# A change to a kernel

A Trainium2 kernel in Tile. Each change is traced through the code before it is run; then its result is given, and at the end why.

## The inputs

From the reference program:

~~~python
D_MODEL = 1024
BATCH = 1
SEQ = 512
DEPTH = 2
DEC_BATCH = 8
DEC_SEQ = 4
PAST_LEN = 2048
PAGE_SIZE = 128
N_META = 16
N_A_LAYERS = DEPTH // 2
N_B_LAYERS = DEPTH - N_A_LAYERS
RW_HEAD = 64
RW_HEADS = D_MODEL // RW_HEAD
RW_DECAY_LORA = 64
RW_A_LORA = 64
RW_GATE_LORA = 128
GN_EPS = 64e-5
MLA_HEADS = D_MODEL // 128
QK_NOPE = 128
QK_ROPE = 64
V_HEAD = 128
KV_RANK = D_MODEL // 4
Q_RANK = 3 * D_MODEL // 8
ROPE_BASE = 10000.0
Q_BLOCK = 128
ATTN_SCALE = (QK_NOPE + QK_ROPE) ** -0.5
D_FF = 4 * D_MODEL
NORM_EPS = 1e-6
kernel_name = 'rwkv7_mla_yoco_decode_step'
~~~

The reference program's inputs, by name, type and shape:

~~~text
x_prompt: float32 [1, 512, 1024]
x_sample: float32 [8, 4, 1024]
state_wkv: float32 [1, 8, 16, 64, 64]
state_shift: float32 [1, 8, 1024]
cache_latent: float32 [160, 128, 256]
cache_krope: float32 [160, 128, 64]
page_table: int32 [8, 16]
meta_tokens: float32 [16, 1024]
rw_mu: float32 [1, 6, 1024]
rw_wr: float32 [1, 1024, 1024]
rw_wk: float32 [1, 1024, 1024]
rw_wv: float32 [1, 1024, 1024]
rw_wo: float32 [1, 1024, 1024]
rw_w0: float32 [1, 1024]
rw_w1: float32 [1, 1024, 64]
rw_w2: float32 [1, 64, 1024]
rw_a0: float32 [1, 1024]
rw_a1: float32 [1, 1024, 64]
rw_a2: float32 [1, 64, 1024]
rw_g1: float32 [1, 1024, 128]
rw_g2: float32 [1, 128, 1024]
rw_kk: float32 [1, 1024]
rw_ka: float32 [1, 1024]
rw_rk: float32 [1, 16, 64]
rw_lnx_g: float32 [1, 1024]
rw_lnx_b: float32 [1, 1024]
norm_mix: float32 [2, 1024]
norm_ffn: float32 [2, 1024]
ffn_up: float32 [2, 1024, 4096]
ffn_down: float32 [2, 4096, 1024]
kv_norm: float32 [1024]
w_dkv: float32 [1024, 256]
lat_norm: float32 [256]
w_kr: float32 [1024, 64]
w_uk: float32 [256, 8, 128]
w_uv: float32 [256, 8, 128]
w_dq: float32 [1, 1024, 384]
q_norm: float32 [1, 384]
w_uq: float32 [1, 384, 8, 192]
w_o_mla: float32 [1, 1024, 1024]
norm_final: float32 [1024]
~~~

## The kernel

This version passes the check below. Parts that the changes do not touch are left out, as marked.

~~~python
import math
from contextlib import ExitStack, contextmanager
import numpy as np
import concourse.bass as bass
import concourse.tile as tile
from concourse import mybir
F32 = mybir.dt.float32
F32R = mybir.dt.float32r
I32 = mybir.dt.int32
BF16 = mybir.dt.bfloat16
AF = mybir.ActivationFunctionType
ALU = mybir.AluOpType
AX = mybir.AxisListType
PSUM = bass.MemoryType.PSUM
DRAM = bass.MemoryType.DRAM
D = 1024
KT = 8
NMETA = 16
SEQ = 512
TP = SEQ + NMETA
DB = 8
DT = 4
TS = DB * DT
T = TP + TS
TH = T // 2
TA = 256
TPAD = 576
NCH = 9
C = 64
H = 16
NP = 8
# ... lines 32 to 34 left out
NH = 8
RANK = 256
QR = 384
# ... lines 38 to 52 left out
def _consts():
# ... lines 54 to 63 left out
    one = np.concatenate([strict, incl], 1)
    c["mask"] = np.concatenate([one, one], 0)
    seq = np.where(s < 16, 0, 1 + (s - 16) // 4)
    same = (seq[:, None] == seq[None, :]) & (s[:, None] < 48) & (s[None, :] < 48)
    one = np.concatenate([strict * same, incl * same], 1)
    c["maskt"] = np.concatenate([one, one], 0).astype(np.float32)
    sm = (seq[:, None] == np.arange(9)[None, :]) & (s[:, None] < 48)
# ... lines 71 to 110 left out
CW = _o
def lay_out(a):
    f = np.float32
    r = {}
    xt = np.concatenate([a["meta_tokens"], a["x_prompt"][0], a["x_sample"].reshape(TS, D)], 0)
    r["x"] = np.ascontiguousarray(xt.T.reshape(KT, 128, T).transpose(1, 0, 2))
    r["shift"] = np.ascontiguousarray(a["state_shift"][0].T.reshape(KT, 128, DB).transpose(1, 0, 2))
    r["const"] = np.ascontiguousarray(np.concatenate([CONSTS[n] for n in CONSTS], 1).astype(f))
    vec = [a["rw_mu"][0][m] for m in range(6)] + [a["rw_w0"][0], a["rw_a0"][0], a["rw_kk"][0], a["rw_ka"][0],
           a["rw_rk"][0].reshape(-1), a["rw_lnx_g"][0], a["rw_lnx_b"][0], a["norm_mix"][0], a["norm_mix"][1],
           a["norm_ffn"][0], a["norm_ffn"][1], a["kv_norm"], a["norm_final"]]
    r["vec"] = np.ascontiguousarray(np.concatenate([_fm(v) for v in vec], 1))
# ... lines 123 to 138 left out
    nope = pad(_wchunks(uq[:, :, :128].reshape(QR, 1024), 256))
    rop = pad(_wchunks(uq[:, :, 128:].reshape(QR, 512), 256))
# ... lines 141 to 150 left out
    st = a["state_wkv"][0].reshape(DB, NP, 2, 64, 64)
    r["state"] = np.ascontiguousarray(st.transpose(2, 4, 1, 0, 3)).reshape(128, NP, DB, 64)
# ... lines 153 to 160 left out
    lt = cl.reshape(npg, 64, 2, 2, 128).transpose(0, 4, 3, 2, 1).reshape(npg, 128, 256)
    kt = ck.reshape(npg, 64, 2, 64).transpose(0, 2, 3, 1).reshape(npg, 128, 64)
    r["latT"] = np.ascontiguousarray(np.concatenate([lt, kt], 2))
    r["latN"] = np.ascontiguousarray(cl.reshape(npg * 64, 2 * RANK))
    pt = a["page_table"]
    r["pt"] = np.ascontiguousarray(pt.reshape(1, -1))
    r["ptr"] = np.ascontiguousarray(np.repeat(pt.reshape(DB * NPAGE // 2, 2), 64, axis=1).T)
# ... lines 168 to 170 left out
OUT_SHAPES = {
    "o_shift": (128, KT, 9),
    "o_wkvp": (128, NP, 64),
    "o_wkvs": (128, NP, DB, 64),
# ... lines 175 to 178 left out
class Kern:
# ... lines 180 to 182 left out
    ORDER = ["B0 P R C0 P D-1 A1 P E0 P"] * NP
    def __init__(self, tc, I, O):
        self.tc, self.nc, self.I, self.O = tc, tc.nc, I, O
# ... lines 186 to 190 left out
        self.dr = P(name="dr", bufs=1, space=DRAM)
        self.xp = P(name="xp", bufs=1)
        self.wq, self.wi, self.pumps = [], 0, []
        r8 = lambda i: list(range(i, i + 8))
        up, dn = [r8(32), r8(40), r8(56), r8(72)], [r8(48), r8(64), r8(80), r8(88)]
        e = self.EARLY
        early = sum((up[q] + dn[q] for q in range(e)), [])
        late = up[e] + sum((up[q] + dn[q - 1] for q in range(e + 1, 4)), []) + dn[3]
        wo1 = list(range(28, 32))
# ... lines 200 to 210 stand in the diff
        self.npage = I["latT"].shape[0]
    def a(self, name, shape=None, dt=F32):
        return self.ap_.tile(shape or [128, self.wide], dt, tag="a", name=name)
    def b(self, name, shape):
        return self.bq_.tile(shape, F32, tag="b", name=name, bufs=self.nb)
    def s(self, name):
        return self.ap_.tile([128, 2, 64], F32, tag="s", name=name, bufs=self.NS)
# ... lines 218 to 222 left out
    def q(self, st, name, shape):
        return self.a(name, shape) if st else self.ring("r", name, shape, NP)
    def xr(self, name, shape):
        return self.ring("x", name, shape, 2 * KT)
    def pt(self, p, name, shape=None):
        return self.a(name, shape)
    def keep(self, name, shape=None):
        return self.xp.tile(shape or [128, T], F32, tag="keep", name=name, bufs=KT)
# ... lines 231 to 237 left out
    def mm(self, n=TH):
        t = self.ps.tile([128, 1024], F32, tag="mm", name="mm", bufs=2)
        return t.rearrange("p (h n) -> p h n", n=512)[:, :, :n]
    def sm(self):
        return self.ps.tile([128, 512], F32, tag="sm", name="sm", bufs=4)
    def prefetch(self, keep=None):
# ... lines 244 to 248 left out
        nc.sync.dma_start(raw, self.I["wall"][self.wseq[i]])
        tile = keep or (lambda n: self.wp.tile([128, 1024], F32R, tag=n, name=f"{n}{i}"))
        hi, lo = tile("whi"), tile("wlo")
        nc.scalar.copy(hi, raw)
        nc.vector.tensor_sub(lo, raw, hi.bitcast(F32))
        self.wq.append((hi, lo))
    def next_w(self, width=128, used=1024):
        while not self.wq:
            self.prefetch()
        hi, lo = self.wq.pop(0)
        self.prefetch()
        return tuple(t[:, :used].rearrange("p (k m) -> p k m", m=width) for t in (hi, lo))
    def mm3(self, v, w, xs, off, n, first=True, last=True):
        nc = self.nc
        wh, wl = w
        for k, (xh, xl) in enumerate(xs):
            for e, (wt, xt) in enumerate(((wh, xh), (wh, xl), (wl, xh))):
                for h in range(2):
                    nc.tensor.matmul(v[:, h, :], wt[:, k, :], xt[:, off + h * n: off + (h + 1) * n],
                                     start=(first and k == 0 and e == 0), stop=(last and k == len(xs) - 1 and e == 2))
    def pmul(self, out, a, b):
        self.nc.gpsimd.tensor_mul(out, a, b)
    def mmk(self, v, w, xs):
        wh, wl = w
        for k, (xh, xl) in enumerate(xs):
            for e, (wt, xt) in enumerate(((wh, xh), (wh, xl), (wl, xh))):
# ... lines 275 to 278 left out
    def vec(self, name, k):
        i = VI[name] * KT + k
        return self.vecs[:, i:i + 1]
    def vecall(self, name):
        return self.vecs[:, VI[name] * KT:(VI[name] + 1) * KT]
    def low(self):
        tc = self.tc
        @contextmanager
        def lane():
            old = tc.cur_priority
            tc.cur_priority = self.lane
            yield
# ... lines 291 to 293 left out
    def pump(self, n):
        while n > 0 and self.pumps:
            try:
                next(self.pumps[0])
# ... lines 298 to 300 left out
    def split(self, hi, lo, src, gain=None):
        nc = self.nc
        if gain is None:
            nc.scalar.copy(hi, src)
            nc.vector.tensor_sub(lo, src, hi.bitcast(F32))
        else:
            nc.scalar.activation(hi, src, AF.Copy, scale=gain)
            nc.vector.scalar_tensor_tensor(lo, src, gain, hi.bitcast(F32), ALU.mult, ALU.subtract)
# ... lines 309 to 312 left out
    def setup(self):
        nc, cp, I = self.nc, self.cp, self.I
        nc.scalar.preload_act_table_set("natural_log_exp_and_others")
        self.vecs = cp.tile([128, len(VECS) * KT], F32, name="vecs")
        self.cst = cp.tile([128, CW], F32, name="cst")
        self.xin = [self.keep(f"xin{k}") for k in range(KT)]
        nc.scalar.dma_start(self.cst[:, 0:128], I["const"][:, 0:128])
        nc.scalar.dma_start(self.vecs, I["vec"])
        for k in range(KT):
            nc.sync.dma_start(self.xin[k][:, 0:TA], I["x"][:, k, 0:TA])
        for k in range(KT):
            nc.sync.dma_start(self.xin[k][:, TA:T], I["x"][:, k, TA:T])
        nc.scalar.dma_start(self.cst[:, 128:], I["const"][:, 128:])
        self.k = {n: self.cst[:, o:o + w] for n, (o, w) in COFF.items()}
# ... lines 327 to 331 left out
        nc.vector.tensor_scalar_mul(self.neg[:, 0:KT], self.vecall("w0"), -1.0)
        nc.vector.tensor_scalar_mul(self.neg[:, KT:2 * KT], self.vecall("a0"), -1.0)
        nc.vector.tensor_scalar(self.neg[:, 2 * KT:], self.vecall("ka"), -1.0, 1.0, ALU.mult, ALU.add)
    def rwkv(self):
        nc, tc, I, O, dr = self.nc, self.tc, self.I, self.O, self.dr
        cst = self.k
        ident = cst["ident"]
# ... lines 339 to 345 stand in the diff
        VF_D = dr.tile([NP, 128, T], F32, name="VF_D")
        BV_D = dr.tile([NP, 128, T], F32, name="BV_D")
        A_D = dr.tile([2, 2, 4, 8, 64, 64], F32, name="A_D")
        At_D = dr.tile([2, 8, 64, 64], F32, name="At_D")
        X_D = [dr.tile([2, 2, 4, 8, 32, 32], F32, name=f"X_D{i}") for i in range(2)]
        XT_D = [dr.tile([2, 4, 8, 32, 32], F32, name=f"XT_D{i}") for i in range(2)]
        X16_D = dr.tile([3, 2, 8, 16, 16], F32, name="X16_D")
        LE = self.cp.tile([128, NP, 17], F32, name="LE")
# ... lines 354 to 360 left out
        shf = self.a("shf", [128, KT, DB])
        nc.scalar.dma_start(shf, I["shift"])
        def pair(name, k):
            return tuple(self.rp.tile([128, T], F32R, tag="x", name=f"{name}{i}{k}", bufs=2 * KT) for i in "hl")
        def mix(m, k, a=0, b=T, t=None):
            t = self.a(f"mx{m}_{k}") if t is None else t
            nc.vector.scalar_tensor_tensor(t[:, a:b], xx[k][:, a:b], self.vec(f"mu{m}", k), xn[k][:, a:b], ALU.mult, ALU.add)
            return t
        def mixs(m, k, hl, a=0, b=T):
            t = mix(m, k, a, b, None if m == 3 else self.ring("r", f"mx{m}{k}", [128, TPAD], NP))
            self.split(hl[0][:, a:b], hl[1][:, a:b], t[:, a:b])
        xv = [pair("xv", k) for k in range(KT)]
        V = [self.a(f"V{p}") for p in range(NP)]
        spans = (slice(0, TA), slice(TA, T))
        for s in spans:
            q = self.sm()
            n = s.stop - s.start
            for k in range(KT):
# ... lines 379 to 383 left out
                nc.tensor.matmul(q[:, :n], cst["ones"], sq[:, s], start=(k == 0), stop=(k == KT - 1))
# ... lines 385 to 389 left out
        wv = [tuple(t.rearrange("p (k m) -> p k m", m=512) for t in self.wq.pop(0)) for i in range(4)]
        def values(acc, w, k, i):
            xh, xl = xv[k]
            s = spans[i]
            for p in range(4):
                for e, (wt, xt) in enumerate(((w[0], xh), (w[0], xl), (w[1], xh))):
                    nc.tensor.matmul(acc[p][i], wt[:, k % 2, 128 * p:128 * p + 128], xt[:, s], start=(k == 0 and e == 0), stop=(k == KT - 1 and e == 2))
        def accs():
            acc = []
            for p in range(2):
                t = self.ps.tile([128, 1024], F32, tag="mm", name="mm", bufs=2)
                acc.append((t[:, 0:TA], t[:, 512:512 + T - TA]))
            return acc + [(self.sm()[:, :TA], self.sm()[:, :T - TA]) for p in range(2)]
        def leave(acc, half, i):
            for p in range(4):
                (nc.scalar.copy if p % 2 else nc.vector.tensor_copy)(V[4 * half + p][:, spans[i]], acc[p][i])
        acc = accs()
        for i, s in enumerate(spans):
            a, b = s.start, s.stop
            for k in range(KT):
                xk, d = xn[k], xx[k]
                nc.vector.scalar_tensor_tensor(xk[:, s], xk[:, s], self.vec("mix0", k), rstd[:, s], ALU.mult, ALU.mult)
# ... lines 412 to 416 left out
                else:
                    nc.gpsimd.tensor_sub(d[:, TP:T:DT], shf[:, k, :], xk[:, TP:T:DT])
                    nc.scalar.copy(sho[:, k, :], xk[:, TP - 1:T:DT])
                mixs(3, k, xv[k], a, b)
                values(acc, wv[k // 2], k, i)
            leave(acc, 0, i)
        for i in range(2):
            t = self.b(f"l1_{i}", [128, 4, 256])
            nc.sync.dma_start(t.rearrange("p k n -> p (k n)"), I["lora1"][i])
# ... lines 426 to 429 left out
        for j in range(4):
            w = self.next_w(512)
            for k in (2 * j, 2 * j + 1):
                t = self.b(f"lm{k}", [128, 2, T])
                lm.append((mix(1, k, t=self.ring("r", f"lw{k}", [128, TPAD], NP)), mix(4, k, t=t[:, 0]), mix(5, k, t=t[:, 1])))
# ... lines 435 to 442 left out
        for k in range(KT):
# ... lines 444 to 446 left out
            for h in range(2):
                hs = slice(h * TH, (h + 1) * TH)
# ... lines 449 to 455 left out
        nc.scalar.activation(hv(hg), vg, AF.Exp, scale=-1.0)
        nc.scalar.activation(hg[:, :T], hg[:, :T], AF.Ln, bias=1.0)
        nc.scalar.activation(hg[:, :T], hg[:, :T], AF.Exp, scale=-1.0)
        def v_out(p):
# ... lines 460 to 463 left out
            for w0, wn in ((0, 4), (4, 4), (8, 2)):
# ... lines 465 to 472 left out
                qv = q.rearrange("p (w n) -> p w n", n=128)
# ... lines 474 to 478 left out
        xr, xk = [], []
        for k in range(KT):
            xr.append(pair("xr", k))
            mixs(0, k, xr[k])
            v_out(k)
        for k in range(KT):
            xk.append((self.xp.tile([128, T], F32R, tag="keep", name=f"xkh{k}", bufs=KT), self.a(f"xkl{k}", dt=F32R)))
            mixs(2, k, (xk[k][0], xk[k][1][:, :T]))
        def inverse(st):
# ... lines 488 to 491 left out
            src = A_D[st].rearrange("q r c s t -> (q r c) s t")
            for i in range(2):
                for b in range(2):
                    nc.sync.dma_start(N[i][64 * b:64 * b + 64], src[:, 32 * b + 16 * i:32 * b + 16 * i + 16, 32 * b:32 * b + 32])
            yield
            for j in range(31):
# ... lines 498 to 500 left out
                nc.vector.tensor_mul(tmp, X[:, 0:j + 1, j:j + 1].to_broadcast([128, j + 1, n]), nr.to_broadcast([128, j + 1, n]))
                nc.vector.tensor_sub(X[:, 0:j + 1, j + 1:32], X[:, 0:j + 1, j + 1:32], tmp)
                yield
# ... lines 504 to 507 left out
            yield
        def inverse_tail():
# ... lines 510 to 515 left out
            for i in range(3):
                o = slice(16 * i, 16 * i + 16)
                nc.sync.dma_start(N[o], At_D.rearrange("q p s t -> (q p) s t")[:, o, o])
            yield
            for j in range(15):
                n = 15 - j
                tmp = self.a("itmp")[0:48, :(j + 1) * n].rearrange("p (a b) -> p a b", b=n)
                nc.vector.tensor_mul(tmp, X[:, 0:j + 1, j:j + 1].to_broadcast([48, j + 1, n]), N[:, j:j + 1, j + 1:16].to_broadcast([48, j + 1, n]))
                nc.vector.tensor_sub(X[:, 0:j + 1, j + 1:16], X[:, 0:j + 1, j + 1:16], tmp)
                yield
# ... lines 526 to 530 left out
            yield
        G = [dict() for _ in range(NP)]
        rr = [None] * NP
        def sigm(rows, lw2, bias, out_bias, t):
            z = self.mm()
            for h in range(2):
                nc.tensor.matmul(z[:, h, :], lw2[rows], hw[rows, h * TH:(h + 1) * TH], start=True, stop=True)
            nc.scalar.activation(hv(t), z, AF.Exp, scale=-1.0, bias=bias)
# ... lines 539 to 542 left out
        def stage_a(p):
            g = G[p]
            lw2 = self.ring("lw", f"lw{p}", [128, 128], 2, self.ap_)
            nc.sync.dma_start(lw2, I["lora2"][p])
            lw, L = self.a("lw"), self.a("L")
            sigm(halves[0], lw2, self.neg[:, p:p + 1], self.eps[:, 2:3], lw)
            g["av"] = av = sigm(halves[1], lw2, self.neg[:, KT + p:KT + p + 1], 0.0, self.a("av"))
            nc.vector.tensor_tensor_scan(L, cst["d0"], lw, 0.0, ALU.mult, ALU.add)
            nc.gpsimd.tensor_sub(lw, L, lw)
            g["lam"] = lam = self.a("lam")
            nc.scalar.activation(lam, L, AF.Exp, scale=-1.0)
            nc.scalar.activation(L, L, AF.Exp)
            nc.scalar.activation(lw, lw, AF.Exp, scale=-1.0)
            g["ilam"], g["lamp"] = L, lw
            nc.gpsimd.tensor_copy(LE[:, p, 0:8], lam[:, 63:512:64])
            nc.gpsimd.tensor_copy(LE[:, p, 8:17], lam[:, TP - 1:T:DT])
            g["fac"] = fac = self.pt(p, "fac")
            nc.vector.tensor_scalar(fac, av, self.vec("ka", p), self.neg[:, 2 * KT + p:2 * KT + p + 1], ALU.mult, ALU.add)
        def stage_r(p):
            w = self.next_w()
            v = self.mm()
            self.mm3(v, w, xr, 0, TH)
            rr[p] = r = self.ring("r", f"r{p}", [128, TPAD], NP)
            nc.gpsimd.memset(r[:, T:], 0.0)
# ... lines 567 to 574 stand in the diff
            g["kkr"], g["ks"] = kkr, ks = self.ring("r", f"kkr{p}", [128, TPAD], NP), self.a("ks")
            nc.gpsimd.memset(kkr[:, T:], 0.0)
            nc.gpsimd.memset(ks[:, T:], 0.0)
            nc.scalar.activation(hv(kkr), kv, AF.Copy, scale=self.vec("kk", p))
            nc.vector.tensor_mul(hv(ks), kv, hv(g["fac"]))
            g["sq"] = sq = g["fac"]
            nc.scalar.square(sq[:, :T], kkr[:, :T])
        def headsum(src):
            z = self.mm()
            self.mmf(z, cst["bd"], src, TH)
            return z
        def stage_c1(p):
            g = G[p]
            z = headsum(g["sq"])
            nrm = self.pt(p, "nrm")
            nc.scalar.activation(hv(nrm), z, AF.Ln)
# ... lines 591 to 596 stand in the diff
            g["QR"] = QR = self.b(f"QR{p}", [128, NCH, 2, 64])
            nc.vector.tensor_mul(QR[:, :, 0, :], c9(kkr), c9(g["lamp"]))
            nc.vector.tensor_mul(av, av, kkr)
            il = c9(g["ilam"])
            for h2, hs in enumerate(halves):
                nc.vector.tensor_mul(AK[hs, :, h2, :], c9(av)[hs], il[hs])
                self.pmul(AK[hs, :, 1 - h2, :], c9(ks)[hs], il[hs])
            nc.vector.tensor_mul(QR[:, :, 1, :], c9(rs), c9(g["lam"]))
            nc.sync.dma_start(R_D[:, :, p, :].rearrange("c k t -> k c t"), QR[:, :, 1, :])
            nc.vector.scalar_tensor_tensor(rs[:, :T], rs[:, :T], self.vec("rk", p), ks[:, :T], ALU.mult, ALU.mult)
            vv = g["av"]
            nc.sync.dma_start(vv[:, :T], VF_D[p])
            z = headsum(rs)
# ... lines 610 to 620 stand in the diff
                    for h2, hs in enumerate(halves):
# ... lines 622 to 646 stand in the diff
        ch, gate = [[None] * 9, [None] * 9], {}
        def merge(st):
            if st:
                TT[st] = ts = [self.ring("r", f"TT1{i}", [128, 8, 64], NP) for i in range(4)]
            else:
                bt = [self.b(f"TT0{i}", [128, 2, 8, 64]) for i in range(2)]
                TT[st] = ts = [bt[i // 2][:, i % 2] for i in range(4)]
            n12 = [self.q(st, f"n12_{st}{i}", [128, 2, 8, 32]) for i in range(2)]
# ... lines 655 to 657 left out
            for i in range(2):
                for par in range(2):
                    o = 64 * par
                    nc.sync.dma_start(ac(n12[i][o:o + 32]), rc(A_D[st, par, 2 * i:2 * i + 2, :, 0:32, 32:64]))
                    nc.sync.dma_start(ac(xt[i][o:o + 32]), rc(XT_D[st][par, 2 * i:2 * i + 2]))
            for i in range(4):
                for o in (0, 64):
                    nc.gpsimd.memset(ts[i][o + 32:o + 64, :, 0:32], 0.0)
                    for b in range(2):
                        bs = slice(32 * b, 32 * b + 32)
                        nc.sync.dma_start(ts[i][o + 32 * b:o + 32 * b + 32, :, bs], X_D[st][b, o // 64, i].rearrange("c s t -> s c t"))
            yield
            for i in range(2):
                n, x = ac(n12[i]), ac(xt[i])
                z = self.sm()
# ... lines 673 to 678 left out
                yield
                y = self.sm()
# ... lines 681 to 683 left out
                                         start=True, stop=True)
                for r in range(2):
                    for o in (0, 64):
                        nc.vector.tensor_copy(ts[2 * i + r][o:o + 32, :, 32:64], y[o:o + 32, 256 * r:256 * r + 256].rearrange("p (a b) -> p a b", b=32))
                yield
        def pk(q, n):
            return q[:, 0:64 * n].rearrange("p (a n) -> p a n", n=64)
        def load_chunk(st, c):
# ... lines 692 to 708 stand in the diff
            nc.sync.dma_start(d["R"], R_D[c, :, ps, :])
        def together(*gens):
            gens = list(gens)
            while gens:
                for t in list(gens):
                    for _ in range(t[1]):
                        try:
                            next(t[0])
                        except StopIteration:
                            gens.remove(t)
                            break
        def solve(W, V, T_of, prs):
            n = len(prs)
            heads = [(i, pr, par) for i, pr in enumerate(prs) for par in range(2)]
# ... lines 723 to 729 stand in the diff
            q = self.sm()
            for i, pr, par in heads:
                nc.tensor.matmul(q[halves[par], i * 64:i * 64 + 64], T_of(pr)[halves[par]], rb[halves[par], i, :], start=True, stop=True)
            nc.vector.tensor_scalar_mul(V[halves[0], vs, 0, :], pk(q, n)[halves[0]], -1.0)
            nc.scalar.mul(V[halves[1], vs, 1, :], pk(q, n)[halves[1]], -1.0)
            yield
            return heads, vs
        def chunk(st, c, hf):
            d = ch[st][c]
            W, V, AK, R = (d[k] for k in ("W", "V", "AK", "R"))
            Sp = d["S"][hf]
            heads, vs = yield from solve(W, V, lambda pr: TT[st][pr][:, c, :], [2 * hf, 2 * hf + 1])
            q = self.sm()
            for i, pr, par in heads:
                nc.tensor.matmul(q[halves[par], i * 64:i * 64 + 64], AK[:, 2 * pr + par, :], V[:, pr, par, :], start=True, stop=True)
            SL = self.s("SL")
            p0 = 4 * st + 2 * hf
            self.pmul(SL, Sp, LE[:, p0:p0 + 2, c:c + 1].to_broadcast([128, 2, 64]))
            nxt = ch[st][c + 1]
            if c < 7:
                for par in range(2):
                    hs = halves[par]
                    nc.vector.tensor_add(nxt["V"][hs, vs, par, :], pk(q, 2)[hs], SL[hs])
            nxt["S"][hf] = self.s("Sp")
            nc.vector.tensor_add(nxt["S"][hf], pk(q, 2), SL)
            yield
# ... lines 756 to 762 stand in the diff
            yield
        def chunks(st):
            load_chunk(st, 0)
            load_chunk(st, 1)
            d = ch[st][0]
            for hf in range(2):
                d["S"][hf] = self.s("Sp")
                nc.gpsimd.memset(d["S"][hf], 0.0)
            for par in range(2):
                nc.gpsimd.memset(d["V"][halves[par], :, par, :], 0.0)
            yield
            for c in range(8):
                if c % 4 == 0:
                    for p, t in zip((4 * st, 4 * st + 2), self.f2(f"Of{st}_{c}", [128, 2, TA if c == 0 else T - TA], F32)):
                        Of[p, 64 * c] = t
                live = [chunk(st, c, 0), chunk(st, c, 1)]
                while live:
                    for g in list(live):
                        try:
                            next(g)
                        except StopIteration:
                            live.remove(g)
                    yield
                if c + 2 < 9:
                    load_chunk(st, c + 2)
# ... lines 788 to 801 stand in the diff
            W, V, AK, R, Sp = (d[k] for k in ("W", "V", "AK", "R", "S"))
# ... lines 803 to 815 stand in the diff
            yield
            q = self.sm()
            qv = q[:, 0:128].rearrange("p (a m t) -> p a m t", m=2, t=NMETA)
            for pr, par in heads:
                hs = halves[par]
# ... lines 821 to 828 stand in the diff
            while live:
                for g in list(live):
                    try:
                        next(g)
                    except StopIteration:
                        live.remove(g)
                yield
            q = self.sm()
# ... lines 837 to 843 stand in the diff
            yield
        def states(st):
            d = ch[st][8]
            V, AK, Sp = d["V"], d["AK"], d["S"]
            for pr in range(4):
                p = 4 * st + pr
                qa, qb = self.sm(), self.sm()
                s0 = self.a("s0", [128, DB, 64])
                nc.sync.dma_start(s0, I["state"][:, p])
                for par in range(2):
                    hs = halves[par]
                    uvm = self.a("uvm", [128, 9, 64])
                    self.pmul(uvm, V[:, pr, par:par + 1, :].to_broadcast([128, 9, 64]), cst["seqm"].unsqueeze(2).to_broadcast([128, 9, 64]))
                    um = uvm.rearrange("p a b -> p (a b)")
                    nc.tensor.matmul(qb[hs, 0:512], AK[:, 2 * pr + par, :], um[:, 64:576], start=True, stop=True)
                    nc.tensor.matmul(qa[hs, 0:64], AK[:, 2 * pr + par, :], um[:, 0:64], start=True, stop=True)
                Sn = self.a("Sn", [128, 9, 64])
                nc.vector.tensor_add(Sn[:, 0, :], qa[:, 0:64], Sp[pr // 2][:, pr % 2, :])
                nc.vector.tensor_add(Sn[:, 1:9, :], qb.rearrange("p (b n) -> p b n", n=64), s0)
                self.pmul(Sn, Sn, LE[:, p, 8:17].unsqueeze(2).to_broadcast([128, 9, 64]))
                nc.gpsimd.dma_start(O["o_wkvp"][:, p, :], Sn[:, 0, :])
                nc.gpsimd.dma_start(O["o_wkvs"][:, p], Sn[:, 1:9, :])
                yield
        self.lane = tc.cur_priority + 20000
        c0 = chunks(0)
        NPUMP = [0, 0, 0, 0, 4, 4, 4, 4]
        stages = dict(A=stage_a, B=stage_b, C=stage_c1, E=stage_c2, D=stage_d)
        stage_a(0)
        stage_r(0)
        nxt = dict(R=1)
        for p in range(NP):
            for o in self.ORDER[p].split():
                if o == "P":
# ... lines 877 to 883 stand in the diff
                i = p + int(o[1:])
                if 0 <= i < NP - (o[0] == "D"):
                    stages[o[0]](i)
                    if o[0] == "D" and i == 3:
                        inv0 = inverse(0)
                        next(inv0)
                        self.pumps += [inv0, merge(0)]
        self.pump(99)
        stage_d(NP - 1)
        oo, x = {}, []
        self.x = x
        def out(p, a, b):
            n = b - a
            both = range(2)
            gt = lambda c: tc.issue_after(gate[p // 4, c].ins)
            bv = [self.a(f"bv{p + i}_{a}") for i in both]
            for i in both:
                with gt(2 if a == 0 else 5):
                    nc.sync.dma_start(bv[i][:, :n], BV_D[p + i, :, a:b])
            sh = [128, 2, n]
            cen, sq = self.a("cen", sh), self.a("sqo", sh)
            v = self.mm(n)
            for i in both:
                nc.tensor.matmul(v[:, i, :], cst["bd"], Of[p, a][:, i, :], start=True, stop=True)
            for i in both:
                nc.vector.scalar_tensor_tensor(cen[:, i, :], v[:, i, :], -1.0 / 64, Of[p, a][:, i, :], ALU.mult, ALU.add)
            nc.scalar.square(sq, cen)
            yield
            v = self.mm(n)
            for i in both:
                nc.tensor.matmul(v[:, i, :], cst["bd"], sq[:, i, :], start=True, stop=True)
            nc.scalar.activation(sq, v, AF.Ln, scale=1.0 / 64, bias=self.eps[:, 1:2])
            nc.scalar.activation(sq, sq, AF.Exp, scale=-0.5)
            for i in both:
                nc.vector.scalar_tensor_tensor(cen[:, i, :], cen[:, i, :], self.vec("lng", p + i), sq[:, i, :], ALU.mult, ALU.mult)
                nc.vector.scalar_tensor_tensor(cen[:, i, :], cen[:, i, :], self.vec("lnb", p + i), bv[i][:, :n], ALU.add, ALU.add)
            yield
            v = self.mm(n)
            for i in both:
                lg2 = self.ring("lw", f"lg{p + i}_{a}", [128, 128], 2, self.ap_)
                nc.sync.dma_start(lg2, I["lorag"][p + i])
                nc.tensor.matmul(v[:, i, :], lg2, hg[:, a:b], start=True, stop=True)
            nc.vector.tensor_mul(cen, v, cen)
            f2 = self.f2(f"oo{p}_{a}", [128, 2, n])
# ... lines 928 to 931 left out
            yield
        def wo0():
            for j in range(4):
                w = self.next_w(256)
                for i in range(2):
                    m = 2 * j + i
                    t = self.keep(f"x{m}")
                    with tc.issue_after(gate[1, 1].ins):
                        nc.sync.dma_start(t[:, :T], I["x"][:, m, :])
                    x.append(t)
                    ws = tuple(t[:, :, 128 * i:128 * i + 128] for t in w)
                    v = self.mm(512)
                    for h, (a, b) in enumerate(SEG):
                        self.mmk(v[:, h, :b - a], ws, [(oo[p, a][:, 0], oo[p, a][:, 1]) for p in range(4)])
                    for h, (a, b) in enumerate(SEG):
                        nc.vector.tensor_add(x[m][:, a:b], v[:, h, :b - a], x[m][:, a:b])
                    yield
# ... lines 949 to 951 left out
        def wo1(a, b):
            n = b - a
            self.xs[a] = []
            for j in range(4):
                w = self.next_w(256)
                v = self.mm(n)
                f2 = self.f2(f"xs{j}_{a}", [128, 2, n])
                for i in range(2):
                    self.mmk(v[:, i, :], tuple(t[:, :, 128 * i:128 * i + 128] for t in w), [(oo[p, a][:, 0], oo[p, a][:, 1]) for p in range(4, 8)])
                for i in range(2):
# ... lines 962 to 964 left out
                    t = f2[i]
                    self.split(t[:, 0], t[:, 1], xm, self.vec("ffn0", m))
                    self.xs[a].append((t[:, 0], t[:, 1]))
                    if m == 0:
                        nc.scalar.square(acc[:, a:b], xm)
                    else:
                        sq = self.a("psq")
# ... lines 972 to 978 stand in the diff
        SEG = ((0, TA), (TA, T))
        self.cp_ = None
        TTt = self.a("TTt", [128, NP, 64])
        nc.gpsimd.memset(TTt, 0.0)
        inv = inverse(1)
        f = run(c0, out(0, 0, TA), out(2, 0, TA), tail(0), out(0, TA, T), out(2, TA, T), wo0(), states(0))
        it = inverse_tail()
        next(inv)
# ... lines 987 to 999 stand in the diff
            for _ in range(FC):
                next(f, None)
        for _ in f:
            pass
        g = run(out(4, 0, TA), out(6, 0, TA), wo1(0, TA))
        together((c1, 1), (g, 1))
        self.stat_seg(0, TA)
        fa = run(*(self.ffn_seg(q, 0, TA) for q in range(self.EARLY)))
        def last():
            yield from tail(1)
            together((out(4, TA, T), 1), (out(6, TA, T), 1), (fa, 1))
            yield
            yield from states(1)
        together((last(), 1), (fa, 1))
        for _ in wo1(TA, T):
            pass
        rsk.close()
    def begin(self, off, names):
        self.pst = dict(off=off, names=names, acc=None, out={n: [] for n in names})
    def post(self, k):
# ... lines 1020 to 1023 left out
        for name in s["names"]:
            o = NMETA if name in ("mix1", "ffn1") else 0
            hi, lo = self.a(f"h_{name}{k}", dt=F32R), self.a(f"l_{name}{k}", dt=F32R)
            self.split(hi[:, :T - o], lo[:, :T - o], xs[:, o:T], self.vec(name, k))
# ... lines 1028 to 1035 left out
    def stat(self, power):
        s = self.pst
        n = (T - s["off"]) // 2
        v = self.mm(n)
# ... lines 1040 to 1043 left out
    def stat_seg(self, a, b):
        n = b - a
        nc, v = self.nc, self.mm(n)
# ... lines 1047 to 1049 left out
    def ffn_seg(self, q, a, b):
# ... lines 1051 to 1053 left out
        for j in range(4):
            v = self.mm(n)
            for i in range(2):
                self.mmk(v[:, i, :], self.next_w(), self.xs[a])
# ... lines 1058 to 1069 left out
            yield
        for j in range(4):
            v = self.mm(n)
            for i in range(2):
                self.mmk(v[:, i, :], self.next_w(), hid)
            t = self.c("fd", sh)
            nc.vector.tensor_mul(t, v, self.rs[:, a:b].unsqueeze(1).to_broadcast(sh))
            for i in range(2):
                nc.vector.tensor_add(x[2 * j + i][:, a:b], x[2 * j + i][:, a:b], t[:, i, :])
            yield
    def ffn(self, l, off, nxt):
# ... lines 1081 to 1083 left out
        hv = lambda t: t[:, :n2].rearrange("p (h n) -> p h n", n=n)
# ... lines 1085 to 1140 left out
    def mla(self):
        nc, tc, I, O, x = self.nc, self.tc, self.I, self.O, self.x
        ident = self.k["ident"]
        mp = self.mp
        mk = mp.tile([128, 320], BF16, name="mk")
# ... lines 1146 to 1170 left out
        def hv(t, n, off=0):
            return t[:, off:off + 2 * n].rearrange("p (h n) -> p h n", n=n)
# ... lines 1173 to 1264 left out
        qv = q.rearrange("p (r b h t) -> p r b h t", r=2, b=DB, h=NH)
# ... lines 1266 to 1287 left out
        kn, V, oo = [], [], [None] * NH
# ... lines 1289 to 1336 left out
        def scores(h, i):
            a, b = (slice(0, 128), slice(0, 64)) if h % 2 == 0 else (slice(0, 128), slice(64, 128))
            n = 16 + 128 * (i + 1)
            qs = slice(128 * i, 128 * i + 128)
            pt = self.ps.tile([128, 1024], F32, tag="mm", name="mm", bufs=2)
# ... lines 1342 to 1345 left out
            for x in range(nb):
                o, ks = pv[:, x, :], slice(x * w, x * w + w)
# ... lines 1348 to 1365 left out
        def weigh(h, i, PT, Pt):
# ... lines 1367 to 1375 left out
            m, qs = Pm[h % 2], slice(128 * i, 128 * i + 128)
# ... lines 1377 to 1406 left out
        def sample_group(g):
            sc = []
            mx = sp.tile([128, 8], F32, tag="mx", name="mx", bufs=2)
            sm_ = sp.tile([128, 8], F32, tag="smm", name="smm", bufs=2)
            for blk in range(4):
                q = self.sm()
                for pp in range(2):
                    lt = [pages() for _ in range(4)]
# ... lines 1415 to 1479 left out
        def heads():
            late, done = [], []
# ... lines 1482 to 1517 left out
        for j in range(4):
            wv = wuv[j].rearrange("p (i r n) -> p i r n", i=2, r=2)
# ... lines 1520 to 1545 left out
    def run(self):
        self.ap_, self.ask = self.pool("ap", self.NA)
        self.setup()
        self.rwkv()
        self.cp_, e = self.pool("cf", self.NC, "right")
        self.ffn(0, 0, (0, ["mix1", "kvn"]))
        e.close()
        self.mp, e = self.pool("mp", 1, "right")
        self.cp_, e2 = self.pool("cm", 7, "right")
        self.mla()
        e2.close()
        e.close()
        self.cp_, e = self.pool("cl", 24, "right")
        self.ffn(1, NMETA, (NMETA, []))
        self.final()
        e.close()
        self.ask.close()
        self.es.close()
# ... lines 1564 to 1574 left out
def kernel(**inputs):
# ... lines 1576 to 1579 left out
    I = {n: nc.dram_tensor(n, a.shape, mybir.dt.from_np(a.dtype), kind="ExternalInput").ap() for n, a in arrays.items()}
    O = {n: nc.dram_tensor(n, s, F32, kind="ExternalOutput").ap() for n, s in OUT_SHAPES.items()}
# ... lines 1582 to 1585 left out
~~~

## The check

Each version is built for the chip and then run in the instruction-level simulator with its race detector on. The run must end, and the outputs must be finite and agree with the reference within bounds. A version can fail by a data race, a semaphore race, a deadlock, NaN or inf, wrong values, a read of memory that it has not written, or a refusal by the build. The simulator fills memory that was never written with NaN and refuses most reads of bytes that still belong to an earlier tile. Tile gives a tile its slot at its first write; tiles of one tag take their slots in the order in which the code first writes them, while other ready work may be reordered; a deadlock over slots is found when the kernel is built. The race detector takes semaphore waits and drains, with what follows from them, as order. Queue order serves between TensorE's matmuls and transposes, except in the row-tile case below; on another engine it does not order a compute instruction's write after an earlier compute instruction's read, whatever the distance. It also counts as data races, when nothing orders them, two engines on one PSUM bank and 32-partition quadrant, reads included; two matmuls from different row tiles of one tiling mode into one bank and quadrant; and two Pool instructions in which different Q7 cores both read or both write the same 16 partitions, the cores being counted from each operand's start partition. A wait on an engine's compute instruction covers its earlier compute instructions. Most reads of SBUF or PSUM bytes last written under another tensor's name are refused, padding included.

## Change 1, to the kernel above

~~~diff
--- before.py
+++ after.py
@@ -200,11 +200,12 @@
         rk, nxt = [8], dict(R=9)
         for p in range(NP):
             for o in self.ORDER[p].split():
-                if o in nxt and nxt[o] < 16:
+                if o in nxt and nxt[o] < 12:
                     rk.append(nxt[o])
                     nxt[o] += 1
                 elif o == "B0":
                     rk.append(16 + p)
+        rk += list(range(12, 16))
         self.wseq = r8(0) + rk + list(range(24, 28)) + wo1 + early + wo1 + early + late
         self.wseq += range(96, I["wall"].shape[0])
         self.nw = len(self.wseq)
@@ -339,7 +340,7 @@
         hv = lambda t: t[:, :T].rearrange("p (h n) -> p h n", n=TH)
         c9 = lambda t: t.rearrange("p (c n) -> p c n", n=64)
         halves = (slice(0, 64), slice(64, 128))
-        W_D = dr.tile([NCH, 128, H, 128], F32, name="W_D")
+        W_D = dr.tile([2, NCH, 128, H, 64], F32, name="W_D")
         R_D = dr.tile([NCH, 128, NP, 64], F32, name="R_D")
         AK_D = dr.tile([NCH, 128, H, 64], F32, name="AK_D")
         V_D = dr.tile([NCH, 128, NP, 64], F32, name="V_D")
@@ -567,8 +568,9 @@
             nc.scalar.copy(hv(r), v)
         def stage_b(p):
             g = G[p]
-            g["s0"] = s0 = self.pt(p, f"s0_{p}", [128, DB, 64])
-            nc.sync.dma_start(s0, I["state"][:, p])
+            if p < 4:
+                g["s0"] = s0 = self.pt(p, f"s0_{p}", [128, DB, 64])
+                nc.sync.dma_start(s0, I["state"][:, p])
             w = self.next_w()
             kv = self.mm()
             self.mm3(kv, w, xk, 0, TH)
@@ -591,6 +593,8 @@
             nc.scalar.activation(nrm[:, :T], nrm[:, :T], AF.Exp, scale=-0.5)
             nc.vector.scalar_tensor_tensor(g["kkr"][:, :T], nrm[:, :T], 1e12, g["kkr"][:, :T], ALU.min, ALU.mult)
         def stage_c2(p):
+            if p >= 4:
+                return late_c(p)
             g = G[p]
             kkr, ks, av, rs = g["kkr"], g["ks"], g["av"], rr[p]
             g["AK"] = AK = self.b(f"AK{p}", [128, NCH, 2, 64])
@@ -610,11 +614,89 @@
             nc.vector.tensor_mul(hv(vv), z, hv(vv))
             nc.gpsimd.dma_start(BV_D[p], vv[:, :T])
             rr[p] = None
+        def leave_a(p, h2, c0, cn, src):
+            if c0 < 8:
+                nc.sync.dma_start(A_D[p // 4, h2, p % 4, c0:c0 + cn].rearrange("c s t -> s c t"), src)
+            else:
+                nc.sync.dma_start(At_D[h2, p], src[:, 0])
+        def leave_ak(p, AK):
+            ak8 = AK[:, 0:8].rearrange("p c a n -> p c (a n)")
+            self.pmul(ak8, ak8, LE[:, p, 0:8].unsqueeze(2).to_broadcast([128, 8, 128]))
+            akt = self.b(f"akt{p}", [128, NCH, 128])
+            for w in range(3):
+                q = self.sm()
+                for c in range(3):
+                    nc.tensor.transpose(q[:, c * 128:(c + 1) * 128], AK[:, 3 * w + c].rearrange("p a n -> p (a n)"), ident)
+                nc.scalar.copy(akt[:, 3 * w:3 * w + 3, :], q[:, :384].rearrange("p (c n) -> p c n", n=128))
+            nc.sync.dma_start(AK_D[:, :, 2 * p:2 * p + 2, :].rearrange("c s h k -> s c (h k)"), akt)
+        def late_c(p):
+            g = G[p]
+            kkr, ks, av = g["kkr"], g["ks"], g["av"]
+            g["AK"] = AK = self.b(f"AK{p}", [128, NCH, 2, 64])
+            g["Q"] = Q = self.a(f"Q{p}")
+            nc.vector.tensor_mul(Q, kkr, g["lamp"])
+            nc.vector.tensor_mul(av, av, kkr)
+            il = c9(g["ilam"])
+            for h2, hs in enumerate(halves):
+                nc.vector.tensor_mul(AK[hs, :, h2, :], c9(av)[hs], il[hs])
+                self.pmul(AK[hs, :, 1 - h2, :], c9(ks)[hs], il[hs])
+            nc.gpsimd.tensor_copy(QT[:, p - 4, 0, :], Q[:, TP:T])
+        def late_scores(p, m, AK, Q, mask, maskt):
+            for c0, cn in ((0, 4), (4, 4), (8, 1)):
+                sc = self.a(f"sc{m}{p}_{c0}", [128, cn, 2, 64])
+                qs = self.sm()
+                qv = qs[:, :cn * 128].rearrange("p (c h n) -> p c h n", h=2, n=64)
+                for c in range(cn):
+                    for h2, hs in enumerate(halves):
+                        nc.tensor.matmul(qv[:, c, h2], AK[hs, c0 + c].rearrange("p a n -> p (a n)"), c9(Q)[hs, c0 + c], start=True, stop=True)
+                mk = (mask if c0 < 8 else maskt).unsqueeze(1).to_broadcast([128, 2 * cn, 64])
+                nc.vector.tensor_mul(sc.rearrange("p c h n -> p (c h) n"), qv.rearrange("p c h n -> p (c h) n"), mk)
+                if m == 0:
+                    for h2, hs in enumerate(halves):
+                        leave_a(p, h2, c0, cn, sc[hs, :, h2])
+                        nc.scalar.copy(sc[hs, :, h2, :], c9(Q)[hs, c0:c0 + cn])
+                nc.gpsimd.dma_start(W_D[m, c0:c0 + cn, :, 2 * p:2 * p + 2, :].rearrange("c s h t -> s c (h t)"),
+                                    sc.rearrange("p c h t -> p c (h t)"))
+        def late_d(p):
+            g = G[p]
+            late_scores(p, 0, g["AK"], g["Q"], cst["mask"][:, 0:64], cst["maskt"][:, 0:64])
+            G[p] = dict(AK=g["AK"], lam=g["lam"])
+        def late(p):
+            g = G[p]
+            AK = g["AK"]
+            g["s0"] = s0 = self.a(f"s0_{p}", [128, DB, 64])
+            nc.sync.dma_start(s0, I["state"][:, p])
+            bp, vv = self.a("bp"), self.a("vv")
+            nc.sync.dma_start(vv[:, :T], VF_D[p])
+            w = self.next_w()
+            v = self.mm()
+            self.mm3(v, w, xr, 0, TH)
+            yield
+            R = g["lam"]
+            nc.vector.tensor_mul(hv(R), v, hv(R))
+            nc.gpsimd.memset(R[:, T:], 0.0)
+            nc.sync.dma_start(R_D[:, :, p, :].rearrange("c k t -> k c t"), c9(R))
+            nc.gpsimd.tensor_copy(QT[:, p - 4, 1, :], R[:, TP:T])
+            for h2, hs in enumerate(halves):
+                nc.vector.scalar_tensor_tensor(c9(bp)[hs], c9(R)[hs], self.vec("rk", p)[hs], AK[hs, :, 1 - h2, :], ALU.mult, ALU.mult)
+            yield
+            late_scores(p, 1, AK, R, cst["mask"][:, 64:128], cst["maskt"][:, 64:128])
+            yield
+            z = headsum(bp)
+            nc.vector.tensor_mul(hv(vv), z, hv(vv))
+            nc.gpsimd.dma_start(BV_D[p], vv[:, :T])
+            stage_s(p)
+            yield
+            leave_ak(p, AK)
+            G[p] = None
+            yield
         def stage_d(p):
+            if p >= 4:
+                return late_d(p)
             g = G[p]
             AK, QR = g["AK"], g["QR"]
             for c0, cn in ((0, 4), (4, 4), (8, 1)):
-                sc = self.b(f"sc{p}_{c0}", [128, 4, 2, 128])[:, :cn] if cn > 1 else self.a(f"sc{p}_{c0}", [128, 1, 2, 128])
+                sc = (self.b if cn > 1 else self.a)(f"sc{p}_{c0}", [128, 2, cn, 2, 64])
                 m = cst["mask"] if c0 < 8 else cst["maskt"]
                 qs = [self.sm(), self.sm()]
                 for c in range(cn):
@@ -622,25 +704,16 @@
                         nc.tensor.matmul(qs[h2][:, c * 128:(c + 1) * 128], AK[hs, c0 + c].rearrange("p a n -> p (a n)"),
                                          QR[hs, c0 + c].rearrange("p a n -> p (a n)"), start=True, stop=True)
                 for h2, hs in enumerate(halves):
-                    nc.vector.tensor_mul(sc[:, :, h2, :], qs[h2][:, :cn * 128].rearrange("p (a n) -> p a n", n=128),
-                                         m.unsqueeze(1).to_broadcast([128, cn, 128]))
-                    if c0 < 8:
-                        nc.sync.dma_start(A_D[p // 4, h2, p % 4, c0:c0 + cn].rearrange("c s t -> s c t"), sc[hs, :, h2, 0:64])
-                    else:
-                        nc.sync.dma_start(At_D[h2, p], sc[hs, 0, h2, 0:64])
-                    nc.scalar.copy(sc[hs, :, h2, 0:64], QR[hs, c0:c0 + cn, 0, :])
-                nc.gpsimd.dma_start(W_D[c0:c0 + cn, :, 2 * p:2 * p + 2, :].rearrange("c s h t -> s c (h t)"),
-                                    sc.rearrange("p c h t -> p c (h t)"))
-            ak8 = AK[:, 0:8].rearrange("p c a n -> p c (a n)")
-            self.pmul(ak8, ak8, LE[:, p, 0:8].unsqueeze(2).to_broadcast([128, 8, 128]))
+                    nc.vector.tensor_mul(sc[:, :, :, h2, :].rearrange("p m c n -> p c m n"),
+                                         qs[h2][:, :cn * 128].rearrange("p (c m n) -> p c m n", m=2, n=64),
+                                         m.rearrange("p (m n) -> p m n", n=64).unsqueeze(1).to_broadcast([128, cn, 2, 64]))
+                    leave_a(p, h2, c0, cn, sc[hs, 0, :, h2])
+                    nc.scalar.copy(sc[hs, 0, :, h2, :], QR[hs, c0:c0 + cn, 0, :])
+                for m in range(2):
+                    nc.gpsimd.dma_start(W_D[m, c0:c0 + cn, :, 2 * p:2 * p + 2, :].rearrange("c s h t -> s c (h t)"),
+                                        sc[:, m].rearrange("p c h t -> p c (h t)"))
             stage_s(p)
-            akt = self.b(f"akt{p}", [128, NCH, 128])
-            for w in range(3):
-                q = self.sm()
-                for c in range(3):
-                    nc.tensor.transpose(q[:, c * 128:(c + 1) * 128], AK[:, 3 * w + c].rearrange("p a n -> p (a n)"), ident)
-                nc.scalar.copy(akt[:, 3 * w:3 * w + 3, :], q[:, :384].rearrange("p (c n) -> p c n", n=128))
-            nc.sync.dma_start(AK_D[:, :, 2 * p:2 * p + 2, :].rearrange("c s h k -> s c (h k)"), akt)
+            leave_ak(p, AK)
             G[p] = None
         TT = [None, None]
         Of = {}
@@ -692,17 +765,18 @@
             d = ch[st][c] = {"S": [None, None]}
             ps = slice(4 * st, 4 * st + 4)
             if c < 8:
-                d["W"] = tuple(self.xr(f"W{st}_{c}{i}", [128, 4, 128]) for i in range(2))
-                d["V"] = v = self.xr(f"SUV{st}_{c}", [128, 4, 2, 64])
-                d["AK"] = self.xr(f"AKc{st}_{c}", [128, 8, 64])
+                x = self.xr if st else self.keep
+                d["W"] = tuple(x(f"W{st}_{c}{i}", [128, 8, 64]) for i in range(2))
+                d["V"] = v = x(f"SUV{st}_{c}", [128, 4, 2, 64])
+                d["AK"] = (self.xr if st else self.a)(f"AKc{st}_{c}", [128, 8, 64])
                 d["R"] = self.ring("r", f"R{st}_{c}", [128, 4, 64], NP)
             else:
-                d["W"] = tuple(self.a(f"Wt{st}{i}", [128, 4, 128]) for i in range(2))
+                d["W"] = tuple(self.a(f"Wt{st}{i}", [128, 8, 64]) for i in range(2))
                 d["V"] = v = self.a(f"SUVt{st}", [128, 4, 2, 64])
                 d["AK"] = self.a(f"AKt{st}", [128, 8, 64])
                 d["R"] = self.a(f"Rt{st}", [128, 4, 64])
             for i in range(2):
-                gate[st, c] = nc.sync.dma_start(d["W"][i], W_D[c, :, 8 * st + 4 * i:8 * st + 4 * i + 4, :])
+                gate[st, c] = nc.sync.dma_start(d["W"][i], W_D[i, c, :, 8 * st:8 * st + 8, :])
             nc.sync.dma_start(v[64:128, :, 0, :], V_D[c, 64:128, ps, :])
             nc.sync.dma_start(v[0:64, :, 1, :], V_D[c, 0:64, ps, :])
             nc.sync.dma_start(d["AK"], AK_D[c, :, 8 * st:8 * st + 8, :])
@@ -723,7 +797,7 @@
             vs = slice(prs[0], prs[0] + n)
             q = self.sm()
             for i, pr, par in heads:
-                nc.tensor.matmul(q[halves[par], i * 64:i * 64 + 64], W[pr // 2][:, 2 * (pr % 2) + par, 0:64], V[:, pr, par, :], start=True, stop=True)
+                nc.tensor.matmul(q[halves[par], i * 64:i * 64 + 64], W[0][:, 2 * pr + par, :], V[:, pr, par, :], start=True, stop=True)
             rb = self.s("rb")
             nc.scalar.copy(rb, pk(q, n))
             yield
@@ -756,7 +830,7 @@
             q = self.sm()
             for i, pr, par in heads:
                 o = q[halves[par], i * 64:i * 64 + 64]
-                nc.tensor.matmul(o, V[:, pr, par, :], W[pr // 2][:, 2 * (pr % 2) + par, 64:128], start=True, stop=False)
+                nc.tensor.matmul(o, V[:, pr, par, :], W[1][:, 2 * pr + par, :], start=True, stop=False)
                 nc.tensor.matmul(o, Sp[halves[par], i, :], R[halves[par], pr, :], start=False, stop=True)
             o = 64 * (c % 4)
             nc.scalar.copy(Of[p0, TA * (c // 4)][:, :, o:o + 64], pk(q, 2))
@@ -788,14 +862,16 @@
                 if c < 7:
                     ch[st][c] = None
         SQ = self.xp.tile([128, NP, 2, TS], F32, name="SQ")
+        QT = self.a("QT", [128, 4, 2, TS])
         def stage_s(p):
-            s0, QR = G[p]["s0"], G[p]["QR"]
+            s0 = G[p]["s0"]
+            QS = QT[:, p - 4] if p >= 4 else G[p]["QR"][:, 8, :, NMETA:NMETA + TS]
             q = self.sm()
             qv = q[:, 0:2 * TS].rearrange("p (m t) -> p m t", t=TS)
             for b in range(DB):
                 bs = slice(DT * b, DT * b + DT)
                 for hs in halves:
-                    nc.tensor.matmul(qv[hs, :, bs], s0[hs, b, :], QR[hs, 8, :, NMETA + DT * b:NMETA + DT * b + DT], start=True, stop=True)
+                    nc.tensor.matmul(qv[hs, :, bs], s0[hs, b, :], QS[hs, :, bs], start=True, stop=True)
             nc.scalar.copy(SQ[:, p], qv)
         def tail(st):
             d = ch[st][8]
@@ -803,13 +879,11 @@
             heads = [(pr, par) for pr in range(4) for par in range(2)]
             QR = self.a("QRt", [128, 4, 2, NMETA])
             RS = self.a("RS", [128, 4, 48])
-            wv = [W[i].rearrange("p (a b) n -> p a b n", b=2) for i in range(2)]
+            wv = W[0].rearrange("p (a b) n -> p a b n", b=2)
             for par in range(2):
                 hs = halves[par]
-                for i in range(2):
-                    pr = slice(2 * i, 2 * i + 2)
-                    nc.gpsimd.tensor_copy(QR[hs, pr, 0, :], wv[i][hs, :, par, 0:NMETA])
-                    nc.gpsimd.tensor_copy(wv[i][hs, :, par, NMETA:48], SQ[hs, 4 * st + 2 * i:4 * st + 2 * i + 2, 0, :])
+                nc.gpsimd.tensor_copy(QR[hs, :, 0, :], wv[hs, :, par, 0:NMETA])
+                nc.gpsimd.tensor_copy(wv[hs, :, par, NMETA:48], SQ[hs, 4 * st:4 * st + 4, 0, :])
                 nc.gpsimd.tensor_copy(V[hs, :, par, :], ident[hs, 64 * par:64 * par + 64].unsqueeze(1).to_broadcast([64, 4, 64]))
             nc.gpsimd.tensor_copy(QR[:, :, 1, :], R[:, :, 0:NMETA])
             nc.gpsimd.tensor_copy(RS[:, :, NMETA:48], SQ[:, 4 * st:4 * st + 4, 1, :])
@@ -821,8 +895,7 @@
                 nc.tensor.matmul(qv[hs, pr], Sp[pr // 2][hs, pr % 2, :], QR[hs, pr], start=True, stop=True)
             for par in range(2):
                 hs = halves[par]
-                for i in range(2):
-                    nc.vector.tensor_copy(wv[i][hs, :, par, 0:NMETA], qv[hs, 2 * i:2 * i + 2, 0, :])
+                nc.vector.tensor_copy(wv[hs, :, par, 0:NMETA], qv[hs, :, 0, :])
             nc.vector.tensor_copy(RS[:, :, 0:NMETA], qv[:, :, 1, :])
             yield
             live = [solve(W, V, lambda pr: TTt[:, 4 * st + pr, :], [2 * hf, 2 * hf + 1]) for hf in range(2)]
@@ -837,7 +910,7 @@
             for pr, par in heads:
                 hs = halves[par]
                 o = q[hs, pr * 64:pr * 64 + 48]
-                nc.tensor.matmul(o, V[:, pr, par, :], W[pr // 2][:, 2 * (pr % 2) + par, 64:112], start=True, stop=False)
+                nc.tensor.matmul(o, V[:, pr, par, :], W[1][:, 2 * pr + par, 0:48], start=True, stop=False)
                 nc.tensor.matmul(o, ident[hs, 64 * par:64 * par + 64], RS[hs, pr, 0:48], start=False, stop=True)
             for i in range(2):
                 nc.scalar.copy(Of[4 * st + 2 * i, TA][:, :, 512 - TA:T - TA], pk(q, 4)[:, 2 * i:2 * i + 2, 0:48])
@@ -877,7 +950,7 @@
                     self.pump(NPUMP[p])
                     continue
                 if o in nxt:
-                    if nxt[o] < NP:
+                    if nxt[o] < 4:
                         stage_r(nxt[o])
                     nxt[o] += 1
                     continue
@@ -972,7 +1045,7 @@
                         nc.scalar.square(sq[:, :n], xm)
                         nc.vector.tensor_add(acc[:, a:b], acc[:, a:b], sq[:, :n])
                 yield
-        FA, FB, FC = 0, 1, 1
+        FA, FB, FC, FD, FE = 0, 1, 1, 1, 2
         def run(*gens):
             for g in gens:
                 yield from g
@@ -987,13 +1060,20 @@
         next(it)
         for _ in range(FA):
             next(f)
+        lt = run(*(late(p) for p in range(4, NP)))
+        for _ in range(FD):
+            next(lt, None)
         live = run(inv, merge(1))
         for i, _ in enumerate(live):
             next(it, None)
             if i % FB == 0:
                 next(f, None)
+            if i % FE == 0:
+                next(lt, None)
         for _ in it:
             pass
+        for _ in lt:
+            next(f, None)
         c1 = chunks(1)
         for _ in range(21):
             next(c1)
~~~

### Trace

1. The hunks, in order.
- Weight order: `nxt[o] < 12`, with 12..15 appended to `rk`.
- `W_D` becomes `[2, NCH, 128, H, 64]`.
- `stage_b` loads `s0` only for p<4; `stage_c2` and `stage_d` branch to `late_c` and `late_d` for p>=4.
- New `leave_a`, `leave_ak`, `late_c`, `late_scores`, `late_d`, `late`: tags a, b, sm, mm; DRAM tiles `A_D`, `At_D`, `W_D`, `R_D`, `VF_D`, `BV_D`, `AK_D`.
- `stage_d`: `sc` becomes `[128, 2, cn, 2, 64]`, with two `W_D` stores.
- `load_chunk`: W tiles `[128, 8, 64]`; for st=0, W and V come from tag keep and AK from tag a.
- `solve`, `chunk`, `tail` index `W[0]` and `W[1]`.
- New tile `QT`, read by `stage_s` for p>=4.
- `stage_r` stops at 4; generator `lt` is driven beside `inv`, `merge(1)` and `f`.

2. The matmuls of `late_scores`. One PSUM tile serves a whole group: `qs = self.sm()`, `[128, 512]` fp32, 2 KiB per partition, one bank. `qv = qs[:, :cn * 128].rearrange("p (c h n) -> p c h n", h=2, n=64)`. The loop runs `nc.tensor.matmul(qv[:, c, h2], AK[hs, c0 + c].rearrange("p a n -> p (a n)"), c9(Q)[hs, c0 + c], ...)`.
- c=0, h2=0: operands on partitions 0-63 (K=64), stationary 128 columns wide, output partitions 0-127, columns 0-63.
- c=0, h2=1: operands on partitions 64-127, output partitions 0-127, columns 64-127.
- c=3: columns 384-447 from rows 0-63, columns 448-511 from rows 64-127.
- c0=8, cn=1: columns 0-63 and 64-127, the same two row ranges.

3. Are those two different row tiles writing one bank and quadrant? The Trainium skill, "TensorE: Matmul & The Clock Gate", states that the row of a matmul's tile position comes from the start partition of its operands and the column from the start of its output. So h2=0 is row 0 and h2=1 is row 64, both with K=64 and M=128, one tiling mode, and both write all four quadrants of the same bank. The Trainium skill, "PSUM — Partial Sum Buffer", states that different row tiles may not use one bank at once, that disjoint columns do not help, and that software must synchronise them. The old `stage_d` keeps them apart with `qs = [self.sm(), self.sm()]` and writes `qs[h2]`; `late_scores` drops that separation.

4. Does any wait stand between the two? Both matmuls read `AK` and `Q`, written in `late_c`. The h2=0 matmul needs `AK[0:64, :, 0]` (VectorE), `AK[0:64, :, 1]` (Pool) and `Q`. The h2=1 matmul needs the upper halves from the same two engines. Its waits are on VectorE and Pool instructions of `late_c`, and none of those depends on the h2=0 matmul. From c=1 on, every input wait is already met and the matmuls alternate rows 0, 64, 0, 64 with nothing but queue order. The check excludes queue order across row tiles and counts this pair as a race. The first place is `late_d(4)`, reached by `D-1` in the p=5 trip; it recurs for p=5, 6, 7 and for m=1 in `late`. The fault stands whatever the timing.

5. The other row-tiled matmuls. `stage_s` writes `qv[hs, :, bs]` from `s0[hs, b, :]`: rows 0-63 go to output partitions 0-63, rows 64-127 to partitions 64-127, so the quadrants differ. `solve` now reads `W[0][:, 2 * pr + par, :]` on all 128 partitions, row 0 for every head. These add no conflict.

6. Weight order. Each ORDER string is `B0 P R C0 P D-1 A1 P E0 P`. `rk` = 8, 16, 9, 17, 10, 18, 11, 19, 20, 21, 22, 23, 12..15. The consumers: `stage_r(0)`, then B0, R1, B1, R2, B2, R3, B3; the R of p=3 has `nxt` 4 and is skipped; B4..B7 follow. Then 12..15 must go to `late(4..7)` before `wo0` takes 24..27. `late(p)` yields five times, so its `next_w` comes at `lt` steps 1, 6, 11, 16. Step 1 is the FD call; step k+2 falls at i=2k, so step 16 is at i=28. `f` advances once per i. `c0` yields once, then four rounds per chunk (two yields in `solve`, two in `chunk`) plus one round for removal: 1 + 8·5 = 41 steps, before `out` and `tail`. `wo0` begins only after those 41 steps of `f`, so `late(7)` has its weight by then. The order holds.

7. Writers before readers.
- `Q` = `kkr * lamp` at full width; `kkr[:, T:]` is set by the memset, `lamp` is full width from `stage_a`.
- `R = g["lam"]`: `hv(R)` rewrites columns 0..559 and `memset(R[:, T:], 0.0)` the rest, before `R_D` and `late_scores` read it.
- `bp` is written on both halves over all nine chunks; `R·rk·(ks·ilam)` equals `r·rk·ks`, since `lam·ilam` is 1. It reads `AK` before `leave_ak` scales it.
- `QT[:, p-4, 0]` comes from `late_c`, `QT[:, p-4, 1]` from `late`, both ahead of `stage_s(p)`. `Q[:, TP:T]` is columns 528..559, chunk 8 offset 16..47, the span the old code read.
- `A_D[1]` is stored in `late_d`, m=0, before `inverse(1)`. `W_D[1]`, `R_D`, `AK_D` for p>=4 are traced before `chunks(1)`, because `for _ in lt` drains the generator.

8. Layout. `W_D[0]` holds mask columns 0:64 with the diagonal half replaced by Q; `W_D[1]` holds columns 64:128. In `stage_d`, `sc[:, :, :, h2, :]` permuted to `p c m n` is 4-D with shape `[128, cn, 2, 64]`, matching `qs[h2]` and the mask. `m` is reused as a loop index only after its last mask use and is reassigned per c0. In `tail`, `wv[hs, :, par, ...]` covers four pairs, as do `QR[hs, :, 0, :]` and the `SQ` slice. Head index 2·pr+par matches the `8 * st:8 * st + 8` load.

9. Slots. `xr` (16 slots of tag x) stays live until `late(7)`, which is why st=0 leaves that ring. Tag keep has 8 slots, held by `xkh` until `stage_b(7)`, which is traced before `c0` first runs. Chunks 0 and 1 take six, chunk 2 takes two free slots and one of finished chunk 0. Chunk 7 is done before `wo0` takes eight. Tag b carries AK4..AK7 at once plus `akt`, and tag a gains four `lam` and `QT`. `nb` and `NA` are left out, so a slot deadlock cannot be counted. In this phase `merge(0)`'s two TT0 tiles also sit in b, which makes the pressure real but unproved.

10. Weighing. A slot deadlock at build would come first, but the printed lines do not establish it. Weight order, initialisation and layout close on the lines quoted. The two row tiles sharing `qs` in `late_scores` are certain on every schedule and are met in `late_d(4)`. The forecast is a data race on a PSUM bank.

Verdict before the run: it fails with a data race (chance of passing: 7 in 100).

### Result

The version failed with a data race.

~~~text
PsumBankConflict: PSUM bank conflict (core 0): PE WRITE(sm_2502) and the earlier PE WRITE(sm_2502) both use PSUM bank 3, partitions 0-31, and nothing orders them: the earlier instruction is PE instruction #1223 and engine PE is only synchronized with PE instructions through #1174. PSUM collision: two Tensor Engine matmuls from different row tiles (stationary operands at SBUF partitions 0 and 64, tiling mode 64x128) write the same PSUM bank quadrant (partitions 0-127 and 0-127) without ordering. The PE array runs different row tiles of one tiling mode concurrently; on trn2 this is NRT error 1004 (PSUM_COLLISION) at 4 or more fp32 columns per matmul and silently wrong sums at 1-2 columns.
Prior Instruction I-2503 :  PE Matmult wait:S[DVE_49]>=249 out=[dt.float32@sm_2502_set:[[512, 128], [1, 64]]] in=[dt.float32@Q4_2388_set:[[576, 64], [1, 64]], dt.float32@AK4_2387_set:[[1152, 64], [1, 128]]] start_tensor_calc=True stop_tensor_calc=True tile_size=(64, 128) tile_position=(0, 0) 
Current Instruction I-2504 :  PE Matmult out=[dt.float32@sm_2502_set+64:[[512, 128], [1, 64]]] in=[dt.float32@Q4_2388_set+36864:[[576, 64], [1, 64]], dt.float32@AK4_2387_set+73728:[[1152, 64], [1, 128]]] start_tensor_calc=True stop_tensor_calc=True tile_size=(64, 128) tile_position=(64, 0) 
~~~

## Trying a fix

Steps 2 to 4 already found this fault: sm_2502 is `qs` of `late_scores`, operands Q4 and AK4 of p=4; I-2503 at position (0, 0) and I-2504 at (64, 0) are h2=0 and h2=1. The repair tried here gives each row tile its own bank.

~~~diff
--- before.py
+++ after.py
@@ -645,11 +645,11 @@
             for c0, cn in ((0, 4), (4, 4), (8, 1)):
                 sc = self.a(f"sc{m}{p}_{c0}", [128, cn, 2, 64])
-                qs = self.sm()
-                qv = qs[:, :cn * 128].rearrange("p (c h n) -> p c h n", h=2, n=64)
+                qv = [self.sm()[:, :cn * 64].rearrange("p (c n) -> p c n", n=64) for _ in halves]
                 for c in range(cn):
                     for h2, hs in enumerate(halves):
-                        nc.tensor.matmul(qv[:, c, h2], AK[hs, c0 + c].rearrange("p a n -> p (a n)"), c9(Q)[hs, c0 + c], start=True, stop=True)
-                mk = (mask if c0 < 8 else maskt).unsqueeze(1).to_broadcast([128, 2 * cn, 64])
-                nc.vector.tensor_mul(sc.rearrange("p c h n -> p (c h) n"), qv.rearrange("p c h n -> p (c h) n"), mk)
+                        nc.tensor.matmul(qv[h2][:, c], AK[hs, c0 + c].rearrange("p a n -> p (a n)"), c9(Q)[hs, c0 + c], start=True, stop=True)
+                mk = (mask if c0 < 8 else maskt).unsqueeze(1).to_broadcast([128, cn, 64])
+                for h2 in range(2):
+                    nc.vector.tensor_mul(sc[:, :, h2, :], qv[h2], mk)
                 if m == 0:
                     for h2, hs in enumerate(halves):
~~~

Each row range now writes its own `sm` tile, so the two never meet in one bank; reuse of a slot waits for the VectorE read. The tag has four bufs and a group holds two, as in `stage_d`. The message names executed instructions, so the unpatched build had found no slot deadlock. The masked product has the same values in two halves. A second fault in `late` or the new weight order may still be hidden. Chance of passing: 83 in 100.

The patched version passed the check.

The passing run confirms that separate tiles for the two row ranges clear the reported conflict and that the new slot demand builds; the patch was not run on a chip. It cures the fault: no bank receives both row tiles unordered. A wait between the two row tiles would also have ordered them, so separate banks were not the only possible repair. It gives up packing, two `sm` tiles of four per group, each at most half used, instead of one, and a single masked product. The rest of the change stays.

## Why change 1 failed

The deciding rule, from the message and from the Trainium skill, "PSUM — Partial Sum Buffer": different row tiles of one tiling mode may not write one bank and quadrant unsynchronized, so queue order is not enough. Before the change, `qs = [self.sm(), self.sm()]` with `qs[h2]` in `stage_d` protected all eight pairs. By that page a chip would be harmed: 64 columns per matmul raise error 1004 (chip not run).

The trace in hindsight. The forecast was right. Steps 2 to 4 decided it and named the reported pair.

Step 4 is off in one detail: it gives the h2=1 matmul waits on VectorE and Pool, but the message shows I-2504 with no wait at all. Its conclusion, that nothing orders the pair, holds.

Step 9 left the slot count open because `nb` and `NA` are left out; the run reached the simulator, so the build found no slot deadlock. The patched version changes only `late_scores`, and the check found no second fault in it.

To carry over. When a change gathers matmuls of one tiling mode whose operands start at different SBUF partitions (here 0 and 64) into one PSUM bank, check whether their output partitions share a quadrant; if they do, disjoint columns do not help, and each row tile needs its own bank, or a wait or an explicit drain between them.
